# A change to a kernel

A Trainium2 kernel in Tile. Each change is traced through the code before it is run; then its result is given, and at the end why.

## The inputs

From the reference program:

~~~python
D_MODEL = 1024
BATCH = 1
SEQ = 512
DEPTH = 1
PLE_DIM = 256
RET_HEADS = 4
RET_QK_DIM = 256
RET_V_DIM = 512
RET_CHUNK = 128
MLA_HEADS = 8
MLA_NOPE_DIM = 128
MLA_ROPE_DIM = 64
MLA_QK_DIM = MLA_NOPE_DIM + MLA_ROPE_DIM
MLA_V_DIM = 128
MLA_Q_LORA = 384
MLA_KV_LORA = 256
ATTN_BLOCK = 128
D_FF = 4 * D_MODEL
ROPE_BASE = 10000.0
RMS_EPS = 1e-6
RET_QK_W = RET_HEADS * RET_QK_DIM
RET_V_W = RET_HEADS * RET_V_DIM
MLA_V_W = MLA_HEADS * MLA_V_DIM
IN_SIZES = (RET_QK_W, RET_QK_W, RET_V_W, RET_V_W, MLA_Q_LORA, MLA_KV_LORA, MLA_ROPE_DIM, D_MODEL, D_MODEL)
IN_WIDTH = sum(IN_SIZES)
kernel_name = "hybrid_retention_mla_gated_block"
_drawn_inputs = setup_inputs
def setup_inputs(seed: int = 0) -> dict:
    key = jax.random.key(seed)
    ks = jax.random.split(key, 24)
    def dense(k, shape, fan_in):
        return jax.random.normal(k, shape, jnp.float32) * (fan_in ** -0.5)
    def gain(k, n):
        return 1.0 + 0.05 * jax.random.normal(k, (DEPTH, n), jnp.float32)
    x = jax.random.normal(ks[0], (BATCH, SEQ, D_MODEL), jnp.float32)
    p = jax.random.normal(ks[1], (DEPTH, BATCH, SEQ, PLE_DIM), jnp.float32)
    offset = jax.random.randint(ks[2], (BATCH, 1), 0, 1024, dtype=jnp.int32)
    positions = offset + jnp.arange(SEQ, dtype=jnp.int32)[None, :]
    return {
        "x": x,
        "p": p,
        "positions": positions,
        "norm_mix": gain(ks[3], D_MODEL),
        "w_in": dense(ks[4], (DEPTH, D_MODEL, IN_WIDTH), D_MODEL),
        "ret_norm": gain(ks[5], RET_V_W),
        "q_lat_norm": gain(ks[6], MLA_Q_LORA),
        "kv_lat_norm": gain(ks[7], MLA_KV_LORA),
        "w_uq": dense(ks[8], (DEPTH, MLA_Q_LORA, MLA_HEADS * MLA_QK_DIM), MLA_Q_LORA),
        "w_ukv": dense(ks[9], (DEPTH, MLA_KV_LORA, MLA_HEADS * (MLA_NOPE_DIM + MLA_V_DIM)), MLA_KV_LORA),
        "q_norm": gain(ks[10], MLA_QK_DIM),
        "k_norm": gain(ks[11], MLA_QK_DIM),
        "w_br": dense(ks[12], (DEPTH, RET_V_W, D_MODEL), RET_V_W),
        "w_bm": dense(ks[13], (DEPTH, MLA_V_W, D_MODEL), MLA_V_W),
        "w_o": dense(ks[14], (DEPTH, D_MODEL, D_MODEL), D_MODEL),
        "norm_mlp": gain(ks[15], D_MODEL),
        "w_up": dense(ks[16], (DEPTH, D_MODEL, D_FF), D_MODEL),
        "w_down": dense(ks[17], (DEPTH, D_FF, D_MODEL), D_FF),
        "norm_ple": gain(ks[18], D_MODEL),
        "w_ple_gate": dense(ks[19], (DEPTH, D_MODEL, D_MODEL), D_MODEL),
        "w_ple": dense(ks[20], (DEPTH, PLE_DIM, D_MODEL), PLE_DIM),
    }
def setup_inputs(seed=0):
    import zlib
    import numpy as np
    out = dict(_drawn_inputs(seed))
    spreads = {}
    factors = {'ret_norm': 14.997,
     'q_lat_norm': 8.0,
     'kv_lat_norm': 8.0,
     'q_norm': 8.0,
     'k_norm': 8.0,
     'norm_ple': 61.116,
     'norm_mlp': 3.755}
    for name, (base, spread) in spreads.items():
        noise = np.random.default_rng([zlib.crc32(name.encode()), seed]).standard_normal(out[name].shape)
        drawn = base * np.exp(spread * noise) if base else spread * noise
        out[name] = __import__('jax').numpy.asarray(drawn.astype(out[name].dtype))
    for name, factor in factors.items():
        out[name] = (out[name] * factor).astype(out[name].dtype)
    return out
~~~

## The kernel

This version passes the check below. Parts that the changes do not touch are left out, as marked.

~~~python
from contextlib import ExitStack
import numpy as np
import concourse.bass as bass
import concourse.tile as tile
from concourse import mybir
from concourse._compat import with_exitstack
F32 = mybir.dt.float32
F32R = mybir.dt.float32r
I32 = mybir.dt.int32
AF = mybir.ActivationFunctionType
ALU = mybir.AluOpType
AX = mybir.AxisListType
P = 128
S = 512
D = 1024
RH, RQK, RV = 4, 256, 512
MH, NOPE, ROPE, VD = 8, 128, 64, 128
QL, KVL = 384, 256
QKD = NOPE + ROPE
DFF = 4096
EPS = 1e-6
O_RQ, O_RK, O_RV, O_RG, O_CQ, O_CKV, O_KR, O_GR, O_GM = 0, 1024, 2048, 4096, 6144, 6528, 6784, 6848, 7872
G_MIX, G_RET, G_QL, G_KVL, G_QN, G_QA, G_QB, G_KN, G_KR, G_MLP, G_PLE, G_N = (
    0, 8, 24, 27, 29, 30, 31, 32, 33, 34, 42, 50)
C_ID, C_MASK, C_IND, C_INVR, C_INVM, C_SGN, C_N = 0, 128, 256, 260, 261, 262, 263
NDYN, NKEEP, NW, NRAW, NDRAW, AHEAD, PREP, EARLY, PAD = 45, 16, 3, 6, 4, 1, 3, 1, 104
GROUPS = DFF // 1024
def _tiles(w, rows, cols):
    m = w[rows][:, cols]
    nk = m.shape[0] // P
    return m.reshape(nk, P, m.shape[1]).transpose(1, 0, 2).reshape(P, nk * m.shape[1])
def _rng(a, n):
    return np.arange(a, a + n)
def chunk_specs():
    spec = {}
    def add(key, name, rows, cols):
        spec[key] = (len(rows) // P * len(cols), lambda w: _tiles(w[name], rows, cols))
# ... lines 38 to 61 left out
        for key, name in (("bm", "w_bm"), ("o", "w_o"), ("pg", "w_ple_gate")):
            add((key, n), name, full, _rng(n * P, P))
    for h in range(RH):
        for key, o in (("rq", O_RQ), ("rk", O_RK)):
# ... lines 66 to 73 left out
    for kb in range(2):
        for fb in range(2):
            for q in range(RH // 2):
                for c in range(2):
                    add(("w", ("rv", q), kb, fb, c), "w_in", _rng(kb * S + c * 2 * P, 2 * P), _rng(O_RV + (2 * q + fb) * RV, RV))
            for h in range(RH):
                add(("w", ("rg", h), kb, fb, 0), "w_in", _rng(kb * S, S), _rng(O_RG + h * RV + fb * 256, 256))
    for gg in range(GROUPS):
# ... lines 82 to 90 left out
def constants():
# ... lines 92 to 97 left out
    c[:, C_INVM] = np.tile(10000.0 ** (-np.arange(32, dtype=np.float64) / 32), 4)
    c[64:96, C_SGN] = -1.0
    c[96:128, C_SGN] = 1.0
    log_g = np.log1p(-np.exp2(-5.0 - np.arange(RH)))
    diff = (np.arange(640) - 128)[None, :] - np.arange(P)[:, None]
    dec = np.where(diff >= 0, np.exp(np.maximum(diff, 0)[None] * log_g[:, None, None]), 0.0) * RQK ** -0.5
    return c, dec.astype(np.float32)
@with_exitstack
def trunk_layer(ctx: ExitStack, tc: tile.TileContext, xT, pT, pos, gains, const, decay, wstream, outT):
    nc = tc.nc
    cpool = ctx.enter_context(tc.tile_pool(name="cpool", bufs=1))
    small = ctx.enter_context(tc.tile_pool(name="small", bufs=3))
    small.tile([P, PAD], F32, tag="pad", name="pad", bufs=1)
    wpool = ctx.enter_context(tc.tile_pool(name="wpool", bufs=NW))
    keep = ctx.enter_context(tc.tile_pool(name="keep", bufs=NKEEP))
    spill = ctx.enter_context(tc.tile_pool(name="spill", bufs=1, space=bass.MemoryType.DRAM))
    head = ctx.enter_context(ExitStack())
    hpool = head.enter_context(tc.tile_pool(name="hpool", bufs=1))
    dyn = head.enter_context(tc.tile_pool(name="dyn", bufs=NDYN))
    psum = head.enter_context(tc.tile_pool(name="psum", bufs=8, space=bass.MemoryType.PSUM))
    tail = ctx.enter_context(ExitStack())
    hpool.tile([P, 128], F32, tag="pad", name="hpad")
    TT, STT, TS = nc.vector.tensor_tensor, nc.vector.scalar_tensor_tensor, nc.vector.tensor_scalar
    ACT = nc.scalar.activation
    def MM(*a, **k):
        return tc.keep_in_program_order(nc.tensor.matmul(*a, **k))
    def T(name, dtype=F32):
        return dyn.tile([P, S], dtype, tag="t", name=name)
    def K(name, dtype=F32):
        return keep.tile([P, S], dtype, tag="k", name=name)
    def B(name):
        return psum.tile([P, S], F32, tag="ps", name=name)
    def sm(name, m=4, keep=False):
        return small.tile([P, m], F32, tag=name if keep else f"s_{name}", name=name, bufs=1 if keep else 2)
    cst = cpool.tile([P, C_N], F32, tag="cst", name="cst")
    gn = cpool.tile([P, G_N], F32, tag="gn", name="gn")
    ones = cpool.tile([P, 32], F32, tag="ones", name="ones")
    maskr = hpool.tile([P, 3 * P], F32R, tag="maskr", name="maskr")
    identr = hpool.tile([P, P], F32R, tag="identr", name="identr")
    ath = hpool.tile([P, 1408], F32R, tag="ath", name="ath")
    atl = hpool.tile([P, 1408], F32R, tag="atl", name="atl")
    ident = cst[:, C_ID:C_ID + P]
    def g(col):
        return gn[:, col:col + 1]
    def at(j):
        o, n = ((640, 512), (256, 384), (1152, 256), (0, 256))[j]
        return ath[:, o:o + n], atl[:, o:o + n]
    spec = chunk_specs()
    offset, o = {}, 0
    for key, (width, _) in spec.items():
        offset[key] = o
        o += P * width
    steps, wt = [], {}
    def step(key, fn, *args):
        steps.append((key, fn, args))
    def chunk(key):
        width, o = spec[key][0], offset[key]
        fetched.add(key)
        return wstream[o:o + P * width].rearrange("(p c) -> p c", p=P)
    dw, fetched = {}, set()
    def prepare(key):
        if key[0] == "sw":
            _, blk, p, c = key
            def more(raw, kb, fb):
                nc.gpsimd.dma_start(raw, chunk(("w", blk, kb, fb, c)), accum_op=ALU.add)
            if p in (6, 4):
                return more(dw[blk, "t", c], *((0, 0) if p == 6 else (1, 0)))
            kb, fb = {1: (0, 0), 7: (0, 1), 2: (1, 0), 5: (0, 1), 3: (1, 1)}[p]
            nm = f"{blk[0]}{blk[1]}{p}{c}"
            if p == 7 and blk[0] == "dn":
                raw = tail_pool["w"].tile([P, 1024], F32, tag="draw", name="dr_" + nm, bufs=NDRAW)
            else:
                raw = wpool.tile([P, 1024], F32, tag="wraw", name="wr_" + nm, bufs=NRAW)
            nc.sync.dma_start(raw, chunk(("w", blk, kb, fb, c)))
            dw[blk, "t" if p == 7 else p, c] = raw
            if p == 7:
                more(raw, 1, 1)
            elif p == 5:
                more(raw, 0, 0)
            return
        width = spec[key][0]
        nm = "_".join(str(x) for x in key)
        raw = wpool.tile([P, width], F32, tag="wraw", name="wr_" + nm, padded_shape=[P, 1024], bufs=NRAW)
        nc.sync.dma_start(raw, chunk(key))
        dw[key] = raw
    def load_chunk(key):
        sign = 1.0
        if key[0] == "sw":
            _, blk, p, c = key
            raw = dw[blk, "t" if p in (7, 6, 4) else p, c]
            nm = f"{blk[0]}{blk[1]}{p}{c}"
            if p in (1, 4) and blk[0] != "dn":
                sign = -1.0
        else:
            raw = dw[key]
            nm = "_".join(str(x) for x in key)
        width = raw.shape[-1]
        hi = wpool.tile([P, width], F32R, tag="whi", name="wh_" + nm, padded_shape=[P, 1024])
        lo = wpool.tile([P, width], F32R, tag="wlo", name="wl_" + nm, padded_shape=[P, 1024])
        ACT(hi, raw, AF.Copy, scale=sign)
        if sign > 0:
            TT(lo, raw, hi.bitcast(F32), op=ALU.subtract)
        else:
            STT(lo, raw, sign, hi.bitcast(F32), op0=ALU.mult, op1=ALU.subtract)
        wt[key] = (hi, lo)
    def run_steps():
        order = list(dict.fromkeys(k for k, _, _ in steps if k is not None))
        rank = {k: i for i, k in enumerate(order)}
        loaded = prepared = len(wt)
        for key, fn, args in steps:
            if key is not None:
                while loaded < min(len(order), rank[key] + 1 + AHEAD):
                    if prepared == loaded:
                        prepare(order[prepared])
                        prepared += 1
                    load_chunk(order[loaded])
                    loaded += 1
                while prepared < min(len(order), rank[key] + 1 + PREP) and (tail_pool or order[prepared][0] == "sw"):
                    prepare(order[prepared])
                    prepared += 1
                fn(wt[key], *args)
            else:
                fn(*args)
        assert fetched == set(spec), fetched ^ set(spec)
    def mm3(ps, stat, mov, first, last, **k):
        (sh, sl), (mh, ml) = stat, mov
        MM(ps, sl, mh, start=first, stop=False, **k)
        MM(ps, sh, ml, start=False, stop=False, **k)
        MM(ps, sh, mh, start=False, stop=last, **k)
    def cut(pair, a, n=P):
        return pair[0][:, a:a + n], pair[1][:, a:a + n]
    def split(src, name, scale=None, hi=None, lo=None):
        hi = T(name + "h", F32R) if hi is None else hi
        lo = T(name + "l", F32R) if lo is None else lo
        if scale is None:
            ACT(hi, src, AF.Copy)
            TT(lo, src, hi.bitcast(F32), op=ALU.subtract)
        else:
            ACT(hi, src, AF.Copy, scale=scale)
            STT(lo, src, scale, hi.bitcast(F32), op0=ALU.mult, op1=ALU.subtract)
        return hi, lo
    def proj(ps, acts, w, base=0, stride=P, k0=0, k1=None):
        n = len(acts)
        for k in range(k0, n if k1 is None else k1):
            mm3(ps, cut(w, base + (k - k0) * stride), acts[k], k == 0, k == n - 1)
        return ps
    def rsqrt(y, a, m):
        t = sm(f"nt{m}", m)
        TS(y.bitcast(I32), a.bitcast(I32), 1, None, op0=ALU.logical_shift_right)
        TS(y.bitcast(I32), y.bitcast(I32), -1, 0x5F3759DF, op0=ALU.mult, op1=ALU.add)
        for _ in range(3):
            TT(t, y, y, op=ALU.mult)
            STT(t, t, -0.5, a, op0=ALU.mult, op1=ALU.mult)
            STT(y, t, 1.5, y, op0=ALU.add, op1=ALU.mult)
    def stats(st, sq, rows=P, mov=None, first=True, last=True):
        mov = ones[0:rows, 0:1] if mov is None else mov
        for b in range(4):
            MM(st[:, b], sq[0:rows, b * P:b * P + P], mov, start=first and b == 0, stop=last and b == 3,
               skip_group_check=True)
    def blocks(ps, c):
        return ps[:, 0:4 * c].rearrange("p (b c) -> p b c", c=c)
    def bcast(ps, col):
        for b in range(4):
            MM(ps[:, b * P:b * P + P], col(b).to_broadcast((P, P)), ident, is_transpose=True, start=b == 0,
               stop=b == 3, skip_group_check=True)
        return ps
    V = {}
    def aside(name, t):
        d = spill.tile([P, S], F32, tag=name, name=name + "d")
        nc.sync.dma_start(d, t)
        return d
    nc.scalar.dma_start(gn, gains)
    posi = dyn.tile([P, S], I32, tag="t", name="posi")
    nc.gpsimd.dma_start(cst, const)
    nc.gpsimd.dma_start(posi, pos.partition_broadcast(P))
    xs, xg = [], []
    for k in range(8):
        t = T(f"x{k}")
        nc.sync.dma_start(t, xT[:, k])
        xs.append(t)
        if k < 3:
            prepare(("a1", k))
            load_chunk(("a1", k))
            xg.append(split(t, f"xg{k}", g(G_MIX + k)))
    nc.vector.memset(ones, 1.0)
    nc.vector.memset(ath[:, 0:P].bitcast(F32), 0.0)
    nc.vector.memset(atl[:, 0:P].bitcast(F32), 0.0)
    nc.vector.memset(maskr.bitcast(F32), 0.0)
    def first_products(w, k):
        if k == 0:
            V["pA"] = [B(f"pA{n}") for n in range(3)]
        if k >= 3:
            xg.append(split(xs[k], f"xg{k}", g(G_MIX + k)))
        for n in range(3):
            mm3(V["pA"][n], cut(w, n * P), xg[k], k == 0, k == 7)
        ACT(xs[k], xs[k], AF.Square)
        if k:
            TT(xs[0], xs[0], xs[k], op=ALU.add)
    def latent_kv():
        V["ckv"] = [
            split(V["pA"][n], None, g(G_KVL + n), hi=K(f"ckv{n}h", F32R), lo=K(f"ckv{n}l", F32R)) for n in range(2)]
        sq = [T(f"sqkv{n}") for n in range(2)]
        for n in range(2):
            ACT(sq[n], V["pA"][n], AF.Square)
        sqk, kz = T("sqkr"), T("kz")
        ACT(sqk[0:ROPE], V["pA"][2][0:ROPE], AF.Square)
        ACT(kz, V["pA"][2], AF.Copy, scale=g(G_KR))
        TT(sq[0], sq[0], sq[1], op=ALU.add)
        V.update(sqkv=sq[0], sqkr=sqk, kz=kz)
    def latent_q(w, n):
        ps = proj(B(f"pcq{n}"), xg, w)
        V.setdefault("cq", []).append(
            split(ps, None, g(G_QL + n), hi=K(f"cq{n}h", F32R), lo=K(f"cq{n}l", F32R)))
        sq = T(f"sqcq{n}")
        ACT(sq, ps, AF.Square)
        if n:
            TT(V["sqcq"], V["sqcq"], sq, op=ALU.add)
        else:
            V["sqcq"] = sq
    def mean_rsqrt(name, st, n):
        a, r = sm(name + "a"), sm(name, keep=True)
        TS(a, st.rearrange("p b c -> p (b c)"), 1.0 / n, EPS, op0=ALU.mult, op1=ALU.add)
        rsqrt(r, a, 4)
        return r, a
    def x_stats():
        st = blocks(B("stx"), 1)
        stats(st, xs[0])
        V["rx"], _ = mean_rsqrt("rx", st, D)
        V["rx2"] = sm("rx2", keep=True)
        TT(V["rx2"], V["rx"], V["rx"], op=ALU.mult)
    def kv_stats():
        rx, rx2 = V["rx"], V["rx2"]
        pr = bcast(B("prx"), lambda b: rx[:, b:b + 1])
        V["rbc"] = T("rbc")
        ACT(V["rbc"], pr, AF.Copy)
        ps = B("stkv")
# ... lines 334 to 340 left out
        TT(rho, akv, rkv, op=ALU.mult)
        TT(rkv, rkv, rx, op=ALU.mult)
# ... lines 343 to 349 left out
    def q_stats():
        st = blocks(B("stcq"), 1)
        stats(st, V["sqcq"])
        acq, rcq = sm("acq"), sm("rcq")
        TT(acq, st[:, :, 0], V["rx2"], op=ALU.mult)
        TS(acq, acq, 1.0 / QL, EPS, op0=ALU.mult, op1=ALU.add)
        rsqrt(rcq, acq, 4)
        TT(rcq, rcq, V["rx"], op=ALU.mult)
        for i in (2, 3):
            TT(V["f2"][:, :, i], rcq, rcq, op=ALU.mult)
            TS(V["f1"][:, :, i], rcq, QKD ** -0.5, None, op0=ALU.mult)
    def trig(name, posf, inv):
        ang, kf, c_, s_ = T(name + "a"), T(name + "k"), T(name + "c"), T(name + "s")
        TS(ang, posf, inv, None, op0=ALU.mult)
        TS(kf, ang, 1.0 / (2 * np.pi), 12582912.0, op0=ALU.mult, op1=ALU.add)
        TS(kf, kf, 12582912.0, None, op0=ALU.subtract)
        rest = 2 * np.pi
        for bits in (7, 7, 7, 0):
# ... lines 368 to 375 left out
    def mask_parts():
        ACT(maskr[:, P:2 * P], cst[:, C_MASK:C_MASK + P], AF.Copy)
        ACT(identr, ident, AF.Copy)
    def sincos(ang, c_, s_):
        tc.keep_in_program_order(ACT(s_, ang, AF.Sin))
        tc.keep_in_program_order(ACT(c_, ang, AF.Sin, scale=0.5))
        ACT(c_, c_, AF.Square)
        TS(c_, c_, -2.0, 1.0, op0=ALU.mult, op1=ALU.add)
        return c_, s_
    def angles():
        posf = T("posf")
        nc.vector.tensor_copy(posf, posi)
        V["posf"] = posf
        V["am"] = trig("tm", posf, cst[:, C_INVM:C_INVM + 1])
    def tables():
        V["cm"], V["sn"] = sincos(*V["am"])
    def ret_angles():
        V["ar"] = trig("tr", V["posf"], cst[:, C_INVR:C_INVR + 1])
    def ret_sincos():
        V["cr"], V["sr"] = sincos(*V["ar"])
    def rotary_key():
        prh = bcast(B("prho"), lambda b: V["rho"][:, b:b + 1])
        t1, t2, kr, kz = T("t1"), T("t2"), T("krot"), V["kz"]
        TT(t1[0:64], kz[0:64], V["cm"][0:64], op=ALU.mult)
        STT(t2[0:64], kz[64:128], cst[64:128, C_SGN:C_SGN + 1], V["sn"][64:128], op0=ALU.mult, op1=ALU.mult)
        TT(t1[0:64], t1[0:64], t2[0:64], op=ALU.add)
        TT(kr[0:64], t1[0:64], prh[0:64], op=ALU.mult)
        TT(kr[64:128], t1[0:64], prh[0:64], op=ALU.mult)
        V["kp"] = split(kr, "kp")
    H = [dict() for _ in range(MH)]
    zm, mo = [None] * 8, [None] * MH
    def kq_head(w, h):
        for key, acts, base, gain in (("k", V["ckv"], 0, G_KN), ("q", V["cq"], 2 * P, G_QN)):
            ps = proj(B(f"p{key}{h}"), acts, w, base)
            H[h][key] = split(ps, f"{key}{h}", g(gain))
            H[h]["sq" + key] = T(f"sq{key}{h}")
            ACT(H[h]["sq" + key], ps, AF.Square)
    def value_pair(w, p):
        v = []
        for bb in range(2):
# ... lines 416 to 428 left out
    def query_rotary(w, gq):
        V["pa"] = proj(B(f"pqa{gq}"), V["cq"], w, 0, 2 * P)
        V["pb"] = proj(B(f"pqb{gq}"), V["cq"], w, P, 2 * P)
    def rotary_out(gq):
# ... lines 433 to 441 left out
        TT(o1, o1, t1, op=ALU.subtract)
        TT(o2, o2, t2, op=ALU.add)
        TT(sa, sa, sb, op=ALU.add)
        h1, l1 = split(o1, f"qr1{gq}")
        h2, l2 = split(o2, f"qr2{gq}")
        for i in range(4):
            t = dyn.tile([P, S], F32R, tag="qp", name=f"qp{gq}{i}", bufs=6)
# ... lines 449 to 452 left out
    def rotary_stats(gq):
        st = blocks(B(f"sqr{gq}"), 4)
        stats(st, V["sa"], mov=cst[:, C_IND:C_IND + 4])
        for i in range(2):
            ad = sm(f"ad{i}", 16).rearrange("p (b c) -> p b c", c=4)
            for c in range(2):
                nc.vector.tensor_copy(ad[:, :, c], V["skr"])
            TT(ad[:, :, 2:4], st[:, :, 2 * i:2 * i + 2], V["f2"][:, :, 2:4], op=ALU.mult)
            V["ad", 2 * gq + i] = ad
    def pair_sums(p):
        ps = B(f"sums{p}")
        for i, (h, key) in enumerate(((2 * p, "sqk"), (2 * p + 1, "sqk"), (2 * p, "sqq"), (2 * p + 1, "sqq"))):
            MM(ps[32 * i:32 * i + 32], ones, H[h][key], start=True, stop=True, tile_position=(0, 32 * i),
               skip_group_check=True)
        V["sums", p] = T(f"sums{p}")
        ACT(V["sums", p], ps, AF.Copy)
    def pair_stats(p):
        sums, ps = V["sums", p], B(f"st{p}")
# ... lines 471 to 483 left out
        for i in range(2):
            H[2 * p + i].update(rk=rb[:, :, i:i + 1], rq=rb[:, :, 2 + i:3 + i], nsc=nb[:, :, i])
    def head_factor(h):
        d = H[h]
        pb = bcast(B(f"pbk{h}"), lambda b: d["rk"][:, b])
        d["kf"] = T(f"kf{h}")
        ACT(d["kf"], pb, AF.Copy)
    def scores(h):
# ... lines 492 to 497 left out
        for b in range(4):
# ... lines 499 to 512 left out
            nc.vector.tensor_tensor_reduce(out=p, in0=ps[:, 0:used], in1=d["kf"][:, 0:used], scale=1.0, scalar=-3e38,
                                           op0=ALU.mult, op1=ALU.max, accum_out=mx[:, b:b + 1])
            cols.append(p)
        for b0, b1 in ((0, 2), (2, 4)):
            TT(ng[:, b0:b1], mx[:, b0:b1], d["nsc"][:, b0:b1], op=ALU.mult)
            for b in range(b0, b1):
                ACT(cols[b], cols[b], AF.Exp, bias=ng[:, b:b + 1], scale=d["rq"][:, b], accum_out=sums[:, b:b + 1])
            nc.vector.reciprocal(rs[:, b0:b1], sums[:, b0:b1])
            for b in range(b0, b1):
                TS(cols[b], cols[b], rs[:, b:b + 1], None, op0=ALU.mult)
        d["p"] = cols
    def transposes(h):
        pr = H[h]["p"]
        for nm, js, dst in (("a", (3, 1), 128), ("b", (0,), 640), ("c", (2,), 1152)):
            ps = B(f"pt{h}{nm}")
            o = 0
            for j in js:
                for b in range(j, 4):
                    MM(ps[:, o:o + P], pr[b][:, j * P:j * P + P], ident, is_transpose=True, start=o == 0,
                       stop=j == js[-1] and b == 3, skip_group_check=True)
                    o += P
            split(ps[:, 0:o], None, hi=ath[:, dst:dst + o], lo=atl[:, dst:dst + o])
    def attend(h):
        ps = B(f"mo{h}")
        for j in range(4):
            N = max(256, (4 - j) * P)
            mm3(ps[:, S - N:S], H[h]["v"][j], at(j), j == 0, j == 3)
        mo[h] = T(f"mo{h}")
        ACT(mo[h], ps, AF.Copy)
    gate_ps = {}
    def gate_m(w, n, half):
        if half == 0:
            gate_ps[n] = B(f"gm{n}")
        proj(gate_ps[n], xg, w, k0=4 * half, k1=4 * half + 4)
        if half == 1:
            t = T(f"zm{n}")
            TT(t, gate_ps[n], V["rbc"], op=ALU.mult)
            zm[n] = aside(f"zm{n}", t)
    def mo_split(h):
        mo[h] = split(mo[h], f"mos{h}", hi=K(f"mos{h}h", F32R), lo=K(f"mos{h}l", F32R))
    def branch_m(w, n):
        t = T(f"gb{n}")
        nc.sync.dma_start(t, zm[n])
        ps = proj(B(f"bm{n}"), mo, w)
        tc.keep_in_program_order(ACT(t, t, AF.Sigmoid))
        TT(t, t, ps, op=ALU.mult)
        zm[n] = aside(f"am{n}", t)
    ret, sgr, mixed = [None] * 8, [None] * 8, [None] * 8
    R = [dict(rog=[None] * 4, og=[]) for _ in range(RH)]
    xr, xn, XS = [], [], {}
    def norm_x(k):
        t = T(f"xr{k}")
        nc.sync.dma_start(t, xT[:, k])
        STT(t, t, g(G_MIX + k), V["rbc"], op0=ALU.mult, op1=ALU.mult)
        xr.append(t)
        xn.append(split(t, f"xn{k}"))
    def x_operands():
        lo_, hi_ = slice(0, 256), slice(256, 512)
        for p, k0, cs in ((1, 0, lo_), (2, 4, lo_), (4, 4, hi_)):
            XS[p] = [(xn[k0 + k][0][:, cs], xn[k0 + k][1][:, cs]) for k in range(4)]
        def keep_split(p, c, t):
            hl = split(t, None, hi=K(f"s{p}{c}h", F32R), lo=K(f"s{p}{c}l", F32R))
            XS.setdefault(p, []).extend(cut(hl, kk * 256, 256) for kk in range(2))
        ts = [T(f"sx{c}") for c in range(2)]
        for p in (7, 6, 5, 3):
            for c in range(2):
                t = T(f"sy{c}") if p == 5 else ts[c]
                for kk in range(2):
                    k, o = 2 * c + kk, t[:, kk * 256:kk * 256 + 256]
                    if p == 7:
                        TT(o, xr[k][:, hi_], xr[k][:, lo_], op=ALU.subtract)
                    elif p == 6:
                        TT(o, xr[4 + k][:, hi_], o, op=ALU.subtract)
                    elif p == 5:
                        TT(o, xr[k][:, hi_], xr[4 + k][:, hi_], op=ALU.subtract)
                    else:
                        TT(o, xr[4 + k][:, lo_], o, op=ALU.subtract)
                keep_split(p, c, t)
    CHAIN = {1: "a", 6: "a", 5: "a", 3: "a", 7: "c", 4: "c", 2: "b"}
    def seven_out(c, p, ps, name):
        if p in (1, 7, 6):
            to = {1: 11, 7: 22, 6: 21}[p]
            c[to] = T(f"{name}{to}")
            ACT(c[to], ps, AF.Copy, scale=1.0 if p == 7 else -1.0)
            return None
        if p == 3:
            return 12, ps
        to = {2: 11, 5: 22, 4: 21}[p]
        TT(c[to], c[to], ps, op=ALU.subtract if p == 4 else ALU.add)
        return to, c[to]
    rvps, rvc = {}, {}
    def ret_v(w, q, p, c):
        ch = CHAIN[p]
# ... lines 606 to 609 left out
        for k in range(2):
            for i in range(2):
                mm3(rvps[ch][i], cut(XS[p][2 * c + k], i * P), cut(w, k * S, S), p in (1, 7, 2) and c + k == 0,
                    c + k == 2, skip_group_check=True)
        if c == 1:
            for i in range(2):
                done = seven_out(rvc["c"][i], p, rvps[ch][i], f"cv{q}{i}_")
                if done:
                    blk, t = done
                    R[2 * q + blk % 10 - 1].setdefault("v", [None] * 4)[2 * (blk // 10 - 1) + i] = split(t, f"rv{q}{blk}{i}")
    def ret_qk(w, h, key, n, half=None):
        d = R[h]
        if half is None:
            ps = proj(B(f"{key}{h}{n}"), xn, w)
        else:
            if half == 0:
                d["half"] = B(f"{key}{h}{n}")
            ps = proj(d["half"], xg, w, k0=4 * half, k1=4 * half + 4)
            if half == 0:
                return
# ... lines 630 to 634 left out
        else:
            a0, b0 = d[key]
            TT(a0, a0, a, op=ALU.subtract)
            TT(b0, b0, b, op=ALU.add)
            if half is not None:
                TT(a0, a0, V["rbc"], op=ALU.mult)
                TT(b0, b0, V["rbc"], op=ALU.mult)
            d[key] = (split(a0, f"{key}x{h}"), split(b0, f"{key}y{h}"))
    def ret_scores(h):
        d = R[h]
        dec = hpool.tile([P, 640], F32, tag="dec", name=f"dec{h}")
        tc.keep_in_program_order(nc.sync.dma_start(dec, decay[h]))
        for j in range(4):
            N = max(256, (4 - j) * P)
            ps = B(f"rs{h}{j}")
            for c in range(2):
                mm3(ps[:, 0:N], cut(d["rk"][c], j * P), cut(d["rq"][c], S - N, N), c == 0, c == 1)
            s32 = T(f"s{h}{j}")
            d0 = P + S - N - j * P
            TT(s32[:, 0:N], ps[:, 0:N], dec[:, d0:d0 + N], op=ALU.mult)
            split(s32[:, 0:N], None, hi=at(j)[0], lo=at(j)[1])
    def ret_attend(h):
        d = R[h]
        for m in range(4):
            ps = B(f"ro{h}{m}")
            for j in range(4):
                N = max(256, (4 - j) * P)
                mm3(ps[:, S - N:S], cut(d["v"][j], m * P), at(j), j == 0, j == 3)
            t, sq = T(f"og{h}{m}"), T(f"sqo{h}{m}")
            ACT(t, ps, AF.Copy, scale=g(G_RET + 4 * h + m))
            d["og"].append(t)
            ACT(sq, ps, AF.Square)
            if m:
                TT(d["sq"], d["sq"], sq, op=ALU.add)
            else:
                d["sq"] = sq
    def ret_stats(h):
        st = blocks(B(f"so{h}"), 1)
        stats(st, R[h]["sq"])
        R[h]["r"], _ = mean_rsqrt(f"ro{h}", st, RV)
    def ret_factor(h):
        r = R[h]["r"]
        R[h]["bc"] = bcast(B(f"pbo{h}"), lambda b: r[:, b:b + 1])
        for m in range(4):
            TT(R[h]["og"][m], R[h]["og"][m], R[h]["bc"], op=ALU.mult)
    rgps = {}
    def ret_gate(w, h, p):
        ch, d = CHAIN[p], R[h]
        if p in (1, 7, 2):
            rgps[ch] = B(f"rg{h}{p}")
        ps = rgps[ch]
        for o in range(2):
            for k in range(4):
                mm3(ps[:, o * 256:o * 256 + 256], cut(w, k * 256 + o * P), XS[p][k], p in (1, 7, 2) and o + k == 0,
                    o == 1 and k == 3, skip_group_check=True)
        done = seven_out(d.setdefault("z", {}), p, ps, f"z{h}_")
        if done:
            blk, z = done
            sg = T(f"sg{h}{blk}")
            tc.keep_in_program_order(ACT(sg, z, AF.Sigmoid))
            if blk == 12:
                d["z"][12] = T(f"z{h}_12")
            TT(d["z"][blk], z, sg, op=ALU.mult)
    def ret_gated(h):
        d = R[h]
        for m in range(4):
            for r in range(2):
                cs, z = slice(r * 256, r * 256 + 256), d["z"][10 * (r + 1) + 1 + m // 2]
                TT(d["og"][m][:, cs], d["og"][m][:, cs], z[:, m % 2 * 256:m % 2 * 256 + 256], op=ALU.mult)
            d["rog"][m] = split(d["og"][m], f"rog{h}{m}")
    def branch_r(w, h, half):
        for i in range(2):
            n = 2 * half + i
            ps = proj(B(f"br{h}{n}"), R[h]["rog"], w, i * P, 2 * P)
            if h < RH - 1:
                t = T(f"rt{h}{n}")
                ACT(t, ps, AF.Copy)
                if h == 0:
                    ret[n] = aside(f"ret{n}", t)
                else:
                    nc.gpsimd.dma_start(ret[n], t, accum_op=ALU.add)
            else:
                TT(ret[n], ret[n], ps, op=ALU.add)
    def reload(n):
        for l, nm in ((ret, "re"), (zm, "ze")):
            t = T(f"{nm}{n}")
            nc.sync.dma_start(t, l[n])
            l[n] = t
    def gate_r(w, n, half=None):
        if half is None:
            ps = proj(B(f"gr{n}"), xn, w)
        else:
            if half == 0:
                gate_ps["r", n] = B(f"gr{n}")
            ps = proj(gate_ps["r", n], xg, w, k0=4 * half, k1=4 * half + 4)
            if half == 0:
                return
# ... lines 732 to 736 left out
    def mix(n):
        if n < EARLY:
            ACT(sgr[n], sgr[n], AF.Sigmoid)
        TT(ret[n], ret[n], sgr[n], op=ALU.mult)
        TT(ret[n], ret[n], zm[n], op=ALU.add)
        mixed[n] = split(ret[n], f"mix{n}")
    x2g, x3g = [], [None] * 8
    x2d = spill.tile([P, 8, S], F32, tag="x2d", name="x2d")
    tail_pool = {}
    def out_proj(w, n):
        t = T(f"xr{n}")
        nc.sync.dma_start(t, xT[:, n])
        ps = proj(B(f"wo{n}"), mixed, w)
        TT(t, t, ps, op=ALU.add)
        nc.sync.dma_start(x2d[:, n], t)
        x2g.append(split(t, f"x2g{n}", g(G_MLP + n), hi=K(f"x2g{n}h", F32R), lo=K(f"x2g{n}l", F32R)))
        sq = T(f"sq2{n}") if n else keep.tile([P, S], F32, tag="sum", name="sq2", bufs=1)
        ACT(sq, t, AF.Square)
# ... lines 755 to 758 left out
    def open_tail():
        head.close()
        t = tail.enter_context
        tail_pool["a"] = t(tc.tile_pool(name="tacts", bufs=1, reuse_waits="tile"))
        tail_pool["w"] = t(tc.tile_pool(name="tw", bufs=NDRAW, reuse_waits="tile"))
        tail_pool["p"] = t(tc.tile_pool(name="tpsum", bufs=4, space=bass.MemoryType.PSUM, reuse_waits="tile"))
        V["stx2"] = PP("stx2")
    def PP(name):
        return tail_pool["p"].tile([P, 2, S], F32, tag="pp", name=name)
    def A(name, shape, tag, bufs, dtype=F32):
        return tail_pool["a"].tile([P, *shape], dtype, tag=tag, name=name, bufs=bufs)
    def token_stats(name, key):
        st = blocks((V["stx2"] if name == "x2" else PP("st" + name))[:, 0], 1)
        stats(st, V[key])
        V["r" + name], _ = mean_rsqrt("r" + name, st, D)
    def token_factor(name):
        pb = bcast(PP("pb" + name)[:, 0], lambda b: V["r" + name][:, b:b + 1])
        V["bc" + name] = keep.tile([P, S], F32, tag="bc", name="bc" + name, bufs=1)
        ACT(V["bc" + name], pb, AF.Copy)
    up_ps, F, X = {}, {}, {}
    def up(w, gg, n):
        if n % 2 == 0:
            up_ps[gg, n // 2] = PP(f"up{gg}{n}")
        proj(up_ps[gg, n // 2][:, n % 2], x2g, w)
    def up_out(gg, pair):
        if pair % 2 == 0:
            F[gg, pair // 2] = A(f"f{gg}{pair // 2}", (4, S), "f", 4)
        u, ps = F[gg, pair // 2][:, pair % 2 * 2:pair % 2 * 2 + 2], up_ps[gg, pair]
        for i in range(2):
            STT(u[:, i], ps[:, i], 0.0, V["bcx2"], op0=ALU.max, op1=ALU.mult)
        ACT(u, u, AF.Square)
    def xsplit(gg, p, src, scale=None):
        hi = A(f"ch{gg}{p}", (4, 256), "ch", 3, F32R)
        lo = A(f"cl{gg}{p}", (4, 256), "cl", 3, F32R)
        X[gg, p] = split(src, None, scale, hi=hi, lo=lo)
    def combine(gg, p):
        f1, f2 = F[gg, 0], F[gg, 1]
        a11, a21, a12, a22 = f1[:, :, 0:256], f1[:, :, 256:512], f2[:, :, 0:256], f2[:, :, 256:512]
        def tmp(nm):
            return A(f"{nm}_{gg}", (4, 256), "cs", 2)
        if p == 1:
            xsplit(gg, p, a11, -1.0)
        elif p == 7:
            X["s"] = tmp("s")
            TT(X["s"], a21, a11, op=ALU.subtract)
            xsplit(gg, p, X["s"])
        elif p in (6, 3):
            TT(X["s"], a22 if p == 6 else a12, X["s"], op=ALU.subtract)
            xsplit(gg, p, X["s"])
# ... lines 808 to 817 left out
    def down(w, gg, p, c):
        if c == 0:
            dps[p] = dps[onto[p]] if p in onto else PP(f"dn{gg}{p}")
        hi, lo = X[gg, p]
        for k in range(2):
            for i in range(2):
                cs = slice(i * P, i * P + P)
                mm3(dps[p][:, i], (hi[:, 2 * c + k, cs], lo[:, 2 * c + k, cs]), cut(w, k * S, S),
                    p not in onto and c + k == 0, c + k == 2, skip_group_check=True)
    def down_out(gg, p):
        if "d" not in dps:
            dps["d"] = [A(f"d{h}", (2, D), "d", 2) for h in range(2)]
        d = dps["d"]
        c11, c12, c21, c22 = d[0][:, :, 0:S], d[0][:, :, S:D], d[1][:, :, 0:S], d[1][:, :, S:D]
        to, sign = {1: (c11, -1), 7: (c22, 1), 6: (c21, -1), 2: (c11, 1), 5: (c22, 1), 4: (c21, -1), 3: (c12, 1)}[p]
        if gg == 0 and p in (1, 7, 6, 3):
            ACT(to, dps[p], AF.Copy, scale=float(sign))
        else:
            TT(to, to, dps[p], op=ALU.add if sign > 0 else ALU.subtract)
    def ple_in():
        t = A("praw", (2, S), "cs", 2)
        nc.sync.dma_start(t, pT)
        V["pph"] = A("pph", (2, S), "pph", 1, F32R)
        V["ppl"] = A("ppl", (2, S), "ppl", 1, F32R)
        split(t, None, hi=V["pph"], lo=V["ppl"])
    pw, x3 = [], []
    def ple(w, n):
        if n % 2 == 0:
            V["pw"] = A(f"pw{n // 2}", (4, S), "f", 4)
        t, ps = V["pw"][:, n % 2 * 2:n % 2 * 2 + 2], PP(f"pw{n}")
        for i in range(2):
            proj(ps[:, i], [(V["pph"][:, k], V["ppl"][:, k]) for k in range(2)], w, (n % 2 * 2 + i) * P, 4 * P)
        ACT(t, ps, AF.Copy)
        pw.extend([t[:, 0], t[:, 1]])
    def reload_x2():
        for j in range(2):
            t = A(f"x3{j}", (4, S), "x3" if j else "f", 1 if j else 4)
            nc.sync.dma_start(t, x2d[:, 4 * j:4 * j + 4])
            x3.append(t)
    def turn(n):
        ps, t = PP(f"tr{n}"), x3[n // 2][:, n % 2 * 2:n % 2 * 2 + 2]
# ... lines 859 to 862 left out
        TT(t, t, ps, op=ALU.add)
        for i in range(2):
            x3g[2 * n + i] = split(t[:, i], None, g(G_PLE + 2 * n + i), hi=K(f"x3g{2 * n + i}h", F32R),
                                   lo=K(f"x3g{2 * n + i}l", F32R))
        sq = A(f"sq3{n}", (2, S), "cs", 2)
        ACT(sq, t, AF.Square)
        if n == 0:
# ... lines 870 to 872 left out
        if n == 3:
            V["sq3"] = keep.tile([P, S], F32, tag="sum", name="sq3", bufs=1)
            TT(V["sq3"], V["sq3p"][:, 0], V["sq3p"][:, 1], op=ALU.add)
    pg_ps = {}
    def ple_gate(w, n, part=None, cuts=1):
        N = S // cuts
        if n not in pg_ps:
            pg_ps[n] = [PP(f"pg{n}{c}")[:, 0, 0:N] for c in range(cuts)]
        for c, ps in enumerate(pg_ps[n]):
            for k in range(8) if part is None else range(4 * part, 4 * part + 4):
                mm3(ps, cut(w, k * P), cut(x3g[k], c * N, N), k == 0, k == 7)
    def ple_out(n):
        N = S // len(pg_ps[n])
        z = A(f"zg{n}", (S,), "z", 2)
        for c, ps in enumerate(pg_ps[n]):
            cs = slice(c * N, c * N + N)
            TT(z[:, cs], ps, V["bcx3"][:, cs], op=ALU.mult)
            ACT(z[:, cs], z[:, cs], AF.Sigmoid)
            TT(z[:, cs], z[:, cs], pw[n][:, cs], op=ALU.mult)
            TT(z[:, cs], z[:, cs], x3[n // 4][:, n % 4, cs], op=ALU.add)
            nc.sync.dma_start(outT[n * P:n * P + P, cs], z[:, cs])
    fillers = [(("gm", n, half), gate_m, n, half) for n in range(8) for half in range(2)]
    fillers += [((key, 0, n, half), ret_qk, 0, key, n, half) for key in ("rq", "rk") for n in range(2) for half in range(2)]
    fillers += [(("gr", n, half), gate_r, n, half) for n in range(EARLY) for half in range(2)]
    def fill(n=1):
        for _ in range(n):
            if fillers and fillers[0][0] is None:
                step(*fillers.pop(0))
            if fillers:
                step(*fillers.pop(0))
    for k in range(8):
        step(("a1", k), first_products, k)
    step(None, latent_kv)
    step(("cq", 0), latent_q, 0)
# ... lines 907 to 911 left out
    step(("cq", 2), latent_q, 2)
    fill(2)
    step(None, rotary_key)
    step(None, q_stats)
    step(("v", 0), value_pair, 0)
    step(("qr", 0), query_rotary, 0)
    step(("kq", 0), kq_head, 0)
    step(None, mask_parts)
    step(("kq", 1), kq_head, 1)
    step(None, rotary_out, 0)
    fill(3)
    step(None, rotary_stats, 0)
    step(None, pair_sums, 0)
    fill(1)
    step(None, pair_stats, 0)
    fill(2)
    step(None, ret_angles)
    step(None, ret_sincos)
    step(None, head_factor, 0)
    step(None, head_factor, 1)
    for h in range(MH):
        p, more = h // 2, h + 2 < MH
        step(None, scores, h)
        if h % 2 == 0:
            if more:
                step(("kq", h + 2), kq_head, h + 2)
            else:
                fill(2)
            if h:
                step(None, attend, h - 1)
            if more:
                step(("kq", h + 3), kq_head, h + 3)
            else:
                fill(1)
            if h == 2:
                step(("qr", 1), query_rotary, 1)
            step(None, transposes, h)
            if h == 2:
                step(None, rotary_out, 1)
            fill(1)
        else:
            if more:
                if h == 3:
                    step(None, rotary_stats, 1)
                step(None, pair_sums, p + 1)
                step(("v", p + 1), value_pair, p + 1)
                step(None, pair_stats, p + 1)
            else:
                fill(1)
            step(None, attend, h - 1)
            fill(1)
            step(None, transposes, h)
            if more:
                step(None, head_factor, h + 1)
                step(None, head_factor, h + 2)
            fill(1)
        for i in range(3 if h >= 6 else 0):
            step(None, mo_split, 3 * (h - 6) + i)
    fill(1)
    step(None, attend, MH - 1)
    step(None, mo_split, MH - 2)
    fill(len(fillers))
    step(None, mo_split, MH - 1)
    for n in range(8):
        step(("bm", n), branch_m, n)
        step(None, norm_x, n)
    step(None, x_operands)
    for h in range(RH):
        for key in ("rq", "rk"):
            for n in range(2 if h else 0):
                step((key, h, n), ret_qk, h, key, n)
        left = [(("br", h - 1, k), branch_r, h - 1, k) for k in range(4 if h else 0)]
        for p in (1, 7, 2, 6, 5, 4, 3) if h % 2 == 0 else ():
            for c in range(2):
                step(("sw", ("rv", h // 2), p, c), ret_v, h // 2, p, c)
            if left:
                step(*left.pop(0))
        for st in left:
            step(*st)
        for p in (1, 7):
            step(("sw", ("rg", h), p, 0), ret_gate, h, p)
        step(None, ret_scores, h)
        for p in (2, 6):
            step(("sw", ("rg", h), p, 0), ret_gate, h, p)
        step(None, ret_attend, h)
        step(("sw", ("rg", h), 5, 0), ret_gate, h, 5)
        step(None, ret_stats, h)
        for p in (4, 3):
            step(("sw", ("rg", h), p, 0), ret_gate, h, p)
        step(None, ret_factor, h)
        step(None, ret_gated, h)
    for n in range(8):
        step(None, reload, n)
    for n in range(EARLY, EARLY + 2):
        step(("gr", n), gate_r, n)
    for k in range(4):
        step(("br", RH - 1, k), branch_r, RH - 1, k)
        step(None, mix, 2 * k)
        for n in (EARLY + 2 * k + 2, EARLY + 2 * k + 3):
            if n < 8:
                step(("gr", n), gate_r, n)
        step(None, mix, 2 * k + 1)
    for n in range(8):
        step(("o", n), out_proj, n)
    step(None, open_tail)
    def up_pair(gg, pair):
        for n in (2 * pair, 2 * pair + 1):
            step(("up", gg, n), up, gg, n)
            if (gg, n) == (0, 0):
                step(None, token_stats, "x2", "sq2")
            elif (gg, n) == (0, 1):
                step(None, token_factor, "x2")
        step(None, up_out, gg, pair)
# ... lines 1025 to 1029 left out
    for gg in range(GROUPS):
        u = 0
        for p in seq if gg + 1 < GROUPS else [1, 7, 2, "u", 6, "u", 5, 4, 3]:
# ... lines 1033 to 1044 left out
            if p != 3:
                step(None, combine, gg, order[i + 1])
            elif gg + 1 < GROUPS:
                step(None, combine, gg + 1, 1)
            if gg == GROUPS - 1 and p == 6:
# ... lines 1050 to 1073 left out
def _host(inputs):
# ... lines 1075 to 1077 left out
    def cols(a):
        return np.ascontiguousarray(a.reshape(-1, P).T)
    qa, qb = v["q_norm"][128:160], v["q_norm"][160:192]
    ka, kb = v["k_norm"][128:160], v["k_norm"][160:192]
    gains = np.concatenate([
        cols(v["norm_mix"]), cols(v["ret_norm"]), cols(v["q_lat_norm"]), cols(v["kv_lat_norm"]),
        v["q_norm"][:128, None], np.tile(qa, 4)[:, None], np.tile(qb, 4)[:, None],
        v["k_norm"][:128, None], np.concatenate([ka, kb, kb, ka])[:, None],
        cols(v["norm_mlp"]), cols(v["norm_ple"])], axis=1)
    const, dec = constants()
    stream = np.concatenate([fn(w).reshape(-1) for _, fn in chunk_specs().values()])
    return {
        "xT": np.ascontiguousarray(x.T.reshape(8, P, S).transpose(1, 0, 2)),
        "pT": np.ascontiguousarray(np.asarray(inputs["p"])[0, 0].T.reshape(2, P, S).transpose(1, 0, 2)),
        "pos": np.ascontiguousarray(np.asarray(inputs["positions"])[0]),
        "gains": np.ascontiguousarray(gains),
        "const": const,
        "decay": dec,
        "wstream": stream,
    }
def kernel(**inputs):
    import concourse.bacc as _bacc
    from concourse.bass_utils import run_bass_kernel_spmd as _run
    arrays = _host(inputs)
    nc = _bacc.Bacc("TRN2", target_bir_lowering=False, num_devices=1)
    args = [nc.dram_tensor(n, a.shape, mybir.dt.from_np(a.dtype), kind="ExternalInput").ap() for n, a in arrays.items()]
    args.append(nc.dram_tensor("outT", (D, S), F32, kind="ExternalOutput").ap())
    with tile.TileContext(nc) as tc:
        trunk_layer(tc, *args)
    r = _run(nc, [arrays], core_ids=[0])
    return np.ascontiguousarray(r.results[0]["outT"].T)[None]
~~~

## The check

Each version is built for the chip and then run in the instruction-level simulator with its race detector on. The run must end, and the outputs must be finite and agree with the reference within bounds. A version can fail by a data race, a semaphore race, a deadlock, NaN or inf, wrong values, a read of memory that it has not written, or a refusal by the build. The simulator fills memory that was never written with NaN and refuses most reads of bytes that still belong to an earlier tile. Tile gives a tile its slot at its first write; tiles of one tag take their slots in the order in which the code first writes them, while other ready work may be reordered; a deadlock over slots is found when the kernel is built.

## Change 1, to the kernel above

~~~diff
--- before.py
+++ after.py
@@ -178,7 +178,7 @@
         width = spec[key][0]
         nm = "_".join(str(x) for x in key)
         raw = wpool.tile([P, width], F32, tag="wraw", name="wr_" + nm, padded_shape=[P, 1024], bufs=NRAW)
-        nc.sync.dma_start(raw, chunk(key))
+        tc.keep_in_program_order(nc.sync.dma_start(raw, chunk(key))) if key[0] == "a1" else nc.sync.dma_start(raw, chunk(key))
         dw[key] = raw
     def load_chunk(key):
         sign = 1.0
@@ -203,7 +203,7 @@
     def run_steps():
         order = list(dict.fromkeys(k for k, _, _ in steps if k is not None))
         rank = {k: i for i, k in enumerate(order)}
-        loaded = prepared = len(wt)
+        loaded, prepared = len(wt), len(dw)
         for key, fn, args in steps:
             if key is not None:
                 while loaded < min(len(order), rank[key] + 1 + AHEAD):
@@ -264,21 +264,22 @@
     V = {}
     def aside(name, t):
         d = spill.tile([P, S], F32, tag=name, name=name + "d")
-        nc.sync.dma_start(d, t)
+        nc.gpsimd.dma_start(d, t)
         return d
-    nc.scalar.dma_start(gn, gains)
     posi = dyn.tile([P, S], I32, tag="t", name="posi")
-    nc.gpsimd.dma_start(cst, const)
-    nc.gpsimd.dma_start(posi, pos.partition_broadcast(P))
     xs, xg = [], []
     for k in range(8):
-        t = T(f"x{k}")
-        nc.sync.dma_start(t, xT[:, k])
-        xs.append(t)
-        if k < 3:
+        xs.append(T(f"x{k}"))
+        tc.keep_in_program_order(nc.scalar.dma_start(xs[k], xT[:, k]))
+        if k == 0:
+            tc.keep_in_program_order(nc.scalar.dma_start(gn, gains))
+        if k < 6:
             prepare(("a1", k))
-            load_chunk(("a1", k))
-            xg.append(split(t, f"xg{k}", g(G_MIX + k)))
+    tc.keep_in_program_order(nc.sync.dma_start(cst, const))
+    tc.keep_in_program_order(nc.sync.dma_start(posi, pos.partition_broadcast(P)))
+    for k in range(3):
+        load_chunk(("a1", k))
+        xg.append(split(xs[k], f"xg{k}", g(G_MIX + k)))
     nc.vector.memset(ones, 1.0)
     nc.vector.memset(ath[:, 0:P].bitcast(F32), 0.0)
     nc.vector.memset(atl[:, 0:P].bitcast(F32), 0.0)
@@ -566,28 +567,30 @@
         STT(t, t, g(G_MIX + k), V["rbc"], op0=ALU.mult, op1=ALU.mult)
         xr.append(t)
         xn.append(split(t, f"xn{k}"))
-    def x_operands():
+    def x_operand(p):
         lo_, hi_ = slice(0, 256), slice(256, 512)
-        for p, k0, cs in ((1, 0, lo_), (2, 4, lo_), (4, 4, hi_)):
+        if p in (1, 2, 4):
+            k0, cs = {1: (0, lo_), 2: (4, lo_), 4: (4, hi_)}[p]
             XS[p] = [(xn[k0 + k][0][:, cs], xn[k0 + k][1][:, cs]) for k in range(4)]
-        def keep_split(p, c, t):
-            hl = split(t, None, hi=K(f"s{p}{c}h", F32R), lo=K(f"s{p}{c}l", F32R))
-            XS.setdefault(p, []).extend(cut(hl, kk * 256, 256) for kk in range(2))
-        ts = [T(f"sx{c}") for c in range(2)]
-        for p in (7, 6, 5, 3):
-            for c in range(2):
-                t = T(f"sy{c}") if p == 5 else ts[c]
-                for kk in range(2):
-                    k, o = 2 * c + kk, t[:, kk * 256:kk * 256 + 256]
-                    if p == 7:
-                        TT(o, xr[k][:, hi_], xr[k][:, lo_], op=ALU.subtract)
-                    elif p == 6:
-                        TT(o, xr[4 + k][:, hi_], o, op=ALU.subtract)
-                    elif p == 5:
-                        TT(o, xr[k][:, hi_], xr[4 + k][:, hi_], op=ALU.subtract)
-                    else:
-                        TT(o, xr[4 + k][:, lo_], o, op=ALU.subtract)
-                keep_split(p, c, t)
+            return
+        if p == 7:
+            V["sx"] = [T(f"sx{c}") for c in range(2)]
+        XS[p] = []
+        for c in range(2):
+            t = T(f"sy{c}") if p == 5 else V["sx"][c]
+            for kk in range(2):
+                k, o = 2 * c + kk, t[:, kk * 256:kk * 256 + 256]
+                if p == 7:
+                    TT(o, xr[k][:, hi_], xr[k][:, lo_], op=ALU.subtract)
+                elif p == 6:
+                    TT(o, xr[4 + k][:, hi_], o, op=ALU.subtract)
+                elif p == 5:
+                    TT(o, xr[k][:, hi_], xr[4 + k][:, hi_], op=ALU.subtract)
+                else:
+                    TT(o, xr[4 + k][:, lo_], o, op=ALU.subtract)
+            new = T if p == 7 else K
+            hl = split(t, None, hi=new(f"s{p}{c}h", F32R), lo=new(f"s{p}{c}l", F32R))
+            XS[p].extend(cut(hl, kk * 256, 256) for kk in range(2))
     CHAIN = {1: "a", 6: "a", 5: "a", 3: "a", 7: "c", 4: "c", 2: "b"}
     def seven_out(c, p, ps, name):
         if p in (1, 7, 6):
@@ -672,11 +675,6 @@
         st = blocks(B(f"so{h}"), 1)
         stats(st, R[h]["sq"])
         R[h]["r"], _ = mean_rsqrt(f"ro{h}", st, RV)
-    def ret_factor(h):
-        r = R[h]["r"]
-        R[h]["bc"] = bcast(B(f"pbo{h}"), lambda b: r[:, b:b + 1])
-        for m in range(4):
-            TT(R[h]["og"][m], R[h]["og"][m], R[h]["bc"], op=ALU.mult)
     rgps = {}
     def ret_gate(w, h, p):
         ch, d = CHAIN[p], R[h]
@@ -701,6 +699,11 @@
             for r in range(2):
                 cs, z = slice(r * 256, r * 256 + 256), d["z"][10 * (r + 1) + 1 + m // 2]
                 TT(d["og"][m][:, cs], d["og"][m][:, cs], z[:, m % 2 * 256:m % 2 * 256 + 256], op=ALU.mult)
+    def ret_factor(h):
+        d, r = R[h], R[h]["r"]
+        bc = bcast(B(f"pbo{h}"), lambda b: r[:, b:b + 1])
+        for m in range(4):
+            TT(d["og"][m], d["og"][m], bc, op=ALU.mult)
             d["rog"][m] = split(d["og"][m], f"rog{h}{m}")
     def branch_r(w, h, half):
         for i in range(2):
@@ -945,41 +948,55 @@
                 fill(1)
             if h == 2:
                 step(("qr", 1), query_rotary, 1)
+            if h == 0:
+                fill(1)
             step(None, transposes, h)
             if h == 2:
                 step(None, rotary_out, 1)
-            fill(1)
-        else:
+            if h:
+                fill(1)
+        else:
+            if more:
+                step(None, pair_sums, p + 1)
+                step(("v", p + 1), value_pair, p + 1)
+            else:
+                fill(1)
+            step(None, attend, h - 1)
             if more:
                 if h == 3:
                     step(None, rotary_stats, 1)
-                step(None, pair_sums, p + 1)
-                step(("v", p + 1), value_pair, p + 1)
                 step(None, pair_stats, p + 1)
-            else:
-                fill(1)
-            step(None, attend, h - 1)
             fill(1)
             step(None, transposes, h)
+            fill(1)
             if more:
                 step(None, head_factor, h + 1)
                 step(None, head_factor, h + 2)
-            fill(1)
         for i in range(3 if h >= 6 else 0):
             step(None, mo_split, 3 * (h - 6) + i)
     fill(1)
     step(None, attend, MH - 1)
     step(None, mo_split, MH - 2)
     fill(len(fillers))
+    step(None, norm_x, 0)
+    step(None, norm_x, 1)
     step(None, mo_split, MH - 1)
     for n in range(8):
         step(("bm", n), branch_m, n)
-        step(None, norm_x, n)
-    step(None, x_operands)
+        if n < 2:
+            step(None, norm_x, 2 + n)
+        elif n == 2:
+            step(None, x_operand, 7)
+        elif n < 7:
+            step(None, norm_x, n + 1)
+    for p in (1, 2, 6, 5, 4, 3):
+        step(None, x_operand, p)
     for h in range(RH):
         for key in ("rq", "rk"):
             for n in range(2 if h else 0):
                 step((key, h, n), ret_qk, h, key, n)
+                if (key, n) == ("rq", 0):
+                    step(None, ret_factor, h - 1)
         left = [(("br", h - 1, k), branch_r, h - 1, k) for k in range(4 if h else 0)]
         for p in (1, 7, 2, 6, 5, 4, 3) if h % 2 == 0 else ():
             for c in range(2):
@@ -998,12 +1015,13 @@
         step(None, ret_stats, h)
         for p in (4, 3):
             step(("sw", ("rg", h), p, 0), ret_gate, h, p)
-        step(None, ret_factor, h)
         step(None, ret_gated, h)
     for n in range(8):
         step(None, reload, n)
     for n in range(EARLY, EARLY + 2):
         step(("gr", n), gate_r, n)
+        if n == EARLY:
+            step(None, ret_factor, RH - 1)
     for k in range(4):
         step(("br", RH - 1, k), branch_r, RH - 1, k)
         step(None, mix, 2 * k)
~~~

### Trace

1. The hunks in order.
- prepare: the "a1" weight DMAs on sync are wrapped in `keep_in_program_order`; tag "wraw", `bufs=NRAW` = 6.
- run_steps: `prepared` starts at `len(dw)`.
- `aside` issues from gpsimd; DRAM pool `spill`.
- Opening: x loads and `gn` move to scalar, `cst` and `posi` to sync; six prepares; tags "t", "wraw", "whi", "wlo".
- `x_operand(p)`: the split of product 7 moves from tag "k" (NKEEP = 16) to tag "t" (NDYN = 45).
- `ret_factor` follows `ret_gated` and takes over the `rog` split; tags "ps", "t".
- Attention loop: fills, `rotary_stats`, `pair_stats` and `head_factor` are reordered.
- `norm_x` and `x_operand` are interleaved with `branch_m`.
- `ret_factor(h-1)` runs after ("rq", h, 0); `ret_factor(3)` runs after `gate_r` 1.

2. Counters. Before `run_steps`, `wt` holds a1 0..2 and `dw` holds a1 0..5, so loaded = 3 and prepared = 6. The order begins a1 0..7.
- At rank 0 the bound is 2 and nothing loads.
- At rank 2 the bound is 4; chunk 3 loads without a prepare, since 6 differs from 3.
- At rank 5 the bound is 7; prepared equals loaded at 6, so chunk 6 is prepared and loaded.
- The second loop needs `tail_pool` or an "sw" key, and has neither here.
Each key is prepared once and `fetched` stays complete.

3. Opening slots. Six raws fill six "wraw" slots. Raw 6 needs raw 0 released by `ACT(hi, raw, ...)` and its `TT`, which depend only on that DMA. `whi` 3 needs the matmuls of k = 0, which need `xg0`, written earlier in the code. Does moving `posi` hurt? Its DMA is now written after x0..x7, so it takes the ninth "t" slot of 45. `cst` and `posi` sit behind six weight DMAs that all have free slots. `gn` is loaded after x0 and before the first `g(G_MIX + k)`. All are plain copies of one dtype; the broadcast source of `posi` repeats, which the Trainium skill, "DMA: Bandwidth & Descriptors", permits for a source. No wait points forward here.

4. `aside` on gpsimd is a plain SBUF to DRAM copy. The same page warns that two DMAs on one queue are not ordered. `ret[n]` is now written and then accumulated by `nc.gpsimd.dma_start(ret[n], t, accum_op=ALU.add)` on the same queue. Both name the pool tile `d`, so Tile records write after write on it and supplies the semaphore, as it does for the reload `nc.sync.dma_start(t, l[n])`. The queue order is not what this relies on.

5. Attention order.
- Fill count: h = 0 still has one fill (moved earlier), and odd h keeps its fills.
- `rotary_stats(1)` at h = 3 follows `rotary_out(1)` at h = 2 and precedes `pair_stats(2)`, the consumer of `V["ad", 2]`.
- `attend(h-1)` still precedes `transposes(h)`, which overwrites `ath`.
- `head_factor(h+1)` still follows `pair_stats` and precedes `scores(h+1)`.
- `ad{i}` has two slots, written at gq 0 and gq 1.
The bodies of `pair_stats`, `scores` and `value_pair` are partly left out. The visible producers all come first.

6. `norm_x` order. The calls are 0, 1, then 2 and 3 (n = 0, 1), `x_operand(7)` at n = 2, then 4..7 (n = 3..6). `xr` is appended in index order. Product 7 reads `xr[k]` for k = 0..3 only, all written. Then 1, 2, 6, 5, 4, 3 follow, so `V["sx"]` is updated 7, 6, 3 as before, and `xn[4..7]` exist for p = 2 and 4. `TT(o, xr[4 + k][:, hi_], o, ...)` overwrites `sx` after the split has read it, a tracked write after read. `V["rbc"]` is live until `norm_x(7)`.

7. Tag "k". During `branch_m` the 16 `mos` halves hold all 16 slots until bm 7. Would product 7 at n = 2 wait on them? `new = T if p == 7 else K` sends it to "t". Products 6, 5, 3 take 12 "k" tiles after bm 7, and free them after `ret_gate(3, ...)`, before the 16 `x2g` tiles.

8. Tag "t" in `branch_m`. At the end: `xr` 8, `xn` 16, `sx` 2, s7 4, `rbc` 1, `gb` 1, rotated rq and rk of head 0 at 4 each, `cr` and `sr` 2, `sgr[0]` at most 1. That is 43. `xg` is free once the fillers end. At `mo_split(7)` only six norm tiles are added. `sy` adds one at a time after `rbc` is free. This fits in 45.

9. Tag "t" in retention. The four s7 tiles now live until `ret_gate(3, 7)`. The base is `xn` 16, s7 4, `cr` and `sr` 2, `sgr[0]` 1, total 23.
- h = 0 or 2 after `ret_v`: v of two heads is 16, rq and rk are 8, z11 and z22 are 2, total 49 on that count. This exceeds 45, and the passing code would reach 45 there with `s32` still to come, so the count is checked again.

10. Correction. `ret_v` appends per `i` in 0..1 and per finished block 11, 22, 21, 12: eight splits, 16 tiles, so v stands. rq and rk are two splits each, 8 tiles. The passing base is 19, giving 19 + 16 + 8 + 2 = 45, plus `s32` makes 46. One item is overcounted. `sgr[0]` comes from left-out lines of `gate_r` and may not be a "t" tile; at h = 0 `cr` and `sr` are needed for later heads, and all 16 `xn` are needed by `ret_qk(..., xn, w)` and `gate_r`. Without `sgr[0]` the passing peak at `ret_scores(0)` is 16 + 2 + 16 + 8 + 2 + 1 = 45, exactly NDYN. The constant agrees.

11. The changed peak. `XS[7]` is read by `ret_gate(h, 7)` for every h and `ret_v(1, 7)`, so s7 stays live at `ret_scores(0)`. Before `ret_gate(0, 1)`: 16 + 2 + 4 + 16 + 8 = 46 already. The last v split of `ret_v(0, 3, 1)` needs the 46th slot. Can anything free one? rq and rk are freed by `ret_scores(0)`, which writes `s32`, a later "t" tile, although its matmuls need only PSUM: five banks at most, `rs00`..`rs03`, could run early and release rq and rk. But `MM` is kept in program order, and the matmuls of `ret_gate(0, 1)` and `(0, 7)` precede them; those need a bank each and their weights only. With rvps chain a holding at most 2 banks, 2 for gates and 4 for scores, 8 banks suffice. The "five" above is four.

12. So rq and rk may free early if every bank is available. The load of weights runs on scalar and vector behind the blocked split only once scheduled, and the scheduler may reorder ready work. Then 8 slots return: 38 after v, z11 and z22 40, `s32` 41, z21, og 4 and sq 2 stay within 45. This means step 10's match with 45 was not a hard bound. For h = 1, `ret_factor(0)`: base 22, v 8, og 4, a and b 2, rog 8 gives 44 while og drains; rq and rk then grow to about 8 more with rog held until `branch_r`: 22 + 8 + 8 + 8 + temporaries = 46 and above. The last rk split needs slots, while `branch_r(0)` needs an `rt` slot, though its first matmuls alone do not free rog until all eight banks run; the rk accumulators are drained by then, so eight banks exist. The passing code peaked at 42 plus temporaries here.

13. Forecast. Values, operands and ordering close. At least two places count 46 or more "t" tiles, and escape only if matmuls run ahead through the PSUM banks, with weights of three slots loading in time. The left-out lines of `ret_qk` decide the exact temporaries. With little margin on either escape, a slot deadlock at build is the most likely first failure.

Verdict before the run: it deadlocks (chance of passing: 30 in 100).

### Result

The version deadlocked.

~~~text
DeadlockException: Deadlock detected!
Tile rka11_3896 (needed by I-3898, InstTensorTensor from kernel.py::634) is waiting for a slot of tag 't' of pool 'dyn' (bufs=45); all of that tag's slots are held by gr0_2627, rka10_3861, rkb10_3862, rog00h_3766, rog00l_3767, rog01h_3771, rog01l_3772, rog02h_3776, rog02l_3777, rog03h_3781, rog03l_3782, rqx1h_3822, rqx1l_3823, rqy1h_3826, rqy1l_3827, rv0120h_3342, rv0120l_3343, rv0121h_3346, rv0121l_3347, rv0220h_3250, rv0220l_3251, rv0221h_3255, rv0221l_3256, s70h_2776, s70l_2777, s71h_2782, s71l_2783, trc_940, trs_941, xn0h_2632, xn0l_2633, xn1h_2639, xn1l_2640, xn2h_2687, xn2l_2688, xn3h_27 [cut]
Tile wr_rk_2_0_4510 (needed by I-4511, InstDMACopy from kernel.py::181) is waiting for a slot of tag 'wraw' of pool 'wpool' (bufs=6); all of that tag's slots are held by wr_rg120_4039, wr_rg130_4225, wr_rg150_4111, wr_rg170_3998, wr_rq_2_0_4408, wr_rq_2_1_4450.
Tile wh_rg120_4107 (needed by I-4109, InstActivation from kernel.py::197) is waiting for a slot of tag 'whi' of pool 'wpool' (bufs=3); all of that tag's slots are held by wh_br_0_3_3992, wh_rg110_4035, wh_rg170_4075.
Tile br07_4058 (needed by I-4059, InstMatmult from kernel.py::123) is waiting for a slot of tag 'ps' of pool 'psum' (bufs=8); all of that tag's slots are held by br00_3916, br01_3933, br02_3956, br03_3973, br04_4001, br05_4018, br06_4041, rk11_3871.
If the tiles on a line above must be live at the same time, raise bufs= for their tag or give some of them another tag.
  line 1123, in kernel: with tile.TileContext(nc) as tc:
~~~

## Trying a fix

Step 12 found it at `h = 1`: `rka11` needs a "t" slot before `branch_r` frees eight `rog`. Four `s7` tiles fill the margin. The list of 45 holders is cut amid `xn`. The attention's six "qp" slots stand idle and can hold `s7`.

~~~diff
--- before.py
+++ after.py
@@ -589,5 +589,8 @@
                 else:
                     TT(o, xr[4 + k][:, lo_], o, op=ALU.subtract)
-            new = T if p == 7 else K
+            def new(name, dtype):
+                if p == 7:
+                    return dyn.tile([P, S], dtype, tag="qp", name=name, bufs=6)
+                return K(name, dtype)
             hl = split(t, None, hi=new(f"s{p}{c}h", F32R), lo=new(f"s{p}{c}l", F32R))
             XS[p].extend(cut(hl, kk * 256, 256) for kk in range(2))
~~~

Tag "t" holds 41 tiles where it held 45, which leaves four slots for the last rotation and split of `rk`, as in the passing kernel. The four `s7` tiles fit the six "qp" slots, whose query tiles likely end with `scores(7)`, well before `x_operand(7)`. No space is added. The risk is a later fault, such as the order of `ret_factor(3)` among the reloads, but its count stays near 41. Chance of passing: 84 in 100.

The patched version passed the check.

The run confirms that moving s7 to "qp" closes the shortage and that no second fault shows; the patched version was not run on a chip. It cures the fault and keeps every hunk except the line that put the split of product 7 under "t", though none was tested alone. "stand idle" in the cause rests on left-out lines: the pass shows only that the slots come free in time. Product 7's split now waits for the query tiles to release those slots.

## Why change 1 failed

A tag's live tiles have to fit its `bufs` wherever release depends on a later write of that tag. `rog` is released only after `branch_r` has run all eight `br0n` products. `rk11` keeps its bank until `rka11` and its partner are written; the other seven banks fill and cannot drain, since each needs a later `rt` tile. Before the change, s7 under tag "k" left "t" at 41 here.

On a chip. The build stops while the instructions are being ordered, so no program exists and nothing reaches a chip.

The trace in hindsight. Step 12 decided it: s7 plus held `rog` overflow "t" at rk of head 1.

- Step 1: `gn` does not move to scalar; it was issued from scalar before, and only its place in the order changes.
- Step 10: "One item is overcounted" is false; the message lists `gr0` as a "t" holder. The passing count at `ret_scores(0)` is therefore 46, not "exactly NDYN".
- Step 11: "46 already" omits `gr0` and is 47.
- Step 12: "base 22" is 23, so its 38, 40, 41, 44 and 46 are each one too low. "Eight banks exist" is false: the block comes at `rka11`, before the last split, while `rk11` holds a bank, and seven remain.
- Step 12: "z21, og 4 and sq 2 stay within 45" is false. Added to its own 40 they make 47, and 48 with `gr0`. The failing version got past that point, likely because the matmuls of `ret_attend(0)` ran ahead and released head 0's v.
- Step 12: the passing "42 plus temporaries" is 43 with rq and rk both split.

The other suspected place, 47 tiles after `ret_v(0, 3, 1)`, did not stop the failing version; the message is about head 1. In the patched version it falls to 43, as in the passing kernel, and the 46 at `ret_scores(0)` builds, likely because the score matmuls run ahead. Steps 10 and 12 rested on left-out lines of `gate_r` and `ret_qk`. That `rka11` and its partner drain `rk11` is also inferred from left-out lines of `ret_qk`; the message shows only that `rk11` holds its bank while `rka11` waits.

To carry over. When a long-lived tile moves to another tag, recount that tag's live tiles at each later peak, at the first write that exceeds `bufs`. If release depends on matmuls running ahead, count the PSUM banks left after those held by accumulators that the blocked tile was meant to drain.
